# A change to a kernel

A Trainium2 kernel in raw Bass. Each change is traced through the code before it is run; then its result is given, and at the end why.

## The inputs

From the reference program:

~~~python
D_MODEL = 1024
BATCH = 1
SEQ = 512
DEPTH = 1
MIX_WIDTH = D_MODEL
HEAD_DIM = 64
NSA_HEADS = 8
NSA_KV_GROUPS = 2
HEADS_PER_GROUP = NSA_HEADS // NSA_KV_GROUPS
NSA_WIDTH = NSA_HEADS * HEAD_DIM
KV_WIDTH = NSA_KV_GROUPS * HEAD_DIM
CONV_WIDTH = MIX_WIDTH - NSA_WIDTH
CONV_GROUPS = CONV_WIDTH // HEAD_DIM
CONV_K = 3
CMP_STRIDE = 16
CMP_BLOCK = 2 * CMP_STRIDE
CMP_HIDDEN = 128
SLC_BLOCK = 64
SLC_TOPK = 8
WINDOW = 256
Q_BLOCK = 64
FORCE_BONUS = 1.0e4
N_BUCKETS = 32
MAX_DISTANCE = 128
MEM_HEADS = 4
MEM_HEAD_DIM = 64
MEM_WIDTH = MEM_HEADS * MEM_HEAD_DIM
MEM_LEN = 256
FFN_HIDDEN = -(-8 * D_MODEL // (3 * 256)) * 256
RMS_EPS = 1e-6
NEG_INF = -1e30
IN_SIZES = (NSA_WIDTH,) + (KV_WIDTH,) * 6 + (3 * NSA_HEADS,) + (CONV_WIDTH,) * 3
IN_WIDTH = sum(IN_SIZES)
IN_SPLITS = tuple(int(s) for s in np.cumsum(IN_SIZES)[:-1])
CHUNK = 64
LEFT_CHUNKS = 8
A_HEADS = 8
A_HEAD_DIM = 64
A_WIDTH = A_HEADS * A_HEAD_DIM
REL_CLIP = 128
B_HEADS = 4
B_HEAD_DIM = 128
def setup_inputs(seed=0):
    out = dict(first_inputs(seed))
    for name, value in second_inputs(seed + 1).items():
        if name != "x":
            out[name + "_2"] = value
    return out
def setup_inputs(seed=0):
    import zlib
    import numpy as np
    out = dict(_drawn_inputs(seed))
    spreads = {}
    factors = {'b_ada_2': 6.157,
     'norm1_g_2': 8.0,
     'conv_w_2': 4.907,
     'conv_b_2': 64.0,
     'b_igate_2': 64.0,
     'b_fgate_2': 5.329,
     'rel_bias_2': 8.0,
     'mlstm_norm_g_2': 22.005,
     'norm2_g_2': 8.0,
     'final_g_2': 7.875}
    for name, (base, spread) in spreads.items():
        noise = np.random.default_rng([zlib.crc32(name.encode()), seed]).standard_normal(out[name].shape)
        drawn = base * np.exp(spread * noise) if base else spread * noise
        out[name] = __import__('jax').numpy.asarray(drawn.astype(out[name].dtype))
    for name, factor in factors.items():
        out[name] = (out[name] * factor).astype(out[name].dtype)
    return out
~~~

## The kernel

This version passes the check below. Parts that the changes do not touch are left out, as marked.

~~~python
from contextlib import ExitStack
import math
import numpy as np
import concourse.bass as bass
from concourse import mybir
F32 = mybir.dt.float32
F32R = mybir.dt.float32r
U32 = mybir.dt.uint32
ALU = mybir.AluOpType
ACT = mybir.ActivationFunctionType
AX = mybir.AxisListType
P = 128
T = 512
NT = T // P
D = 1024
KD = D // P
NH, HD = 8, 64
# ... lines 18 to 23 left out
RING = 4
ARENA = 28400
PH = 8
TOPK = 16
# ... lines 28 to 39 stand in the diff
BIG = 1e30
QS = -0.125
SMALL = {}
def small_columns():
    at = 0
# ... lines 45 to 75 left out
def weight_stream(i):
# ... lines 77 to 85 left out
    for w in (i["cmp_k_w1"][0], i["cmp_v_w1"][0]):
        one = w.reshape(4, 8, HD, P).transpose(0, 2, 1, 3).reshape(4, HD, 1024)
# ... lines 88 to 108 left out
    ab = np.concatenate([tile_k(i["w_branch_a_2"][0]), tile_k(i["w_branch_b_2"][0])], axis=2)
    for m in range(KD):
        out += [ga[m:m + 1], ab[m:m + 1], gb[m:m + 1]]
    out.append(tile_k(i["w_out_2"][0]))
    out.append(tile_k(i["w_peer_q_2"][0]))
    keys = i["peer_sub_keys_2"][0].reshape(2, 8, P, P)
# ... lines 115 to 121 stand in the diff
KINDS = ("S" * 24 + "R" * 8 + "S" * (8 + 8) + "SSAAA" * 4 + "SSAA" * (KF - 4) + "S" * 24
         + "S" * (8 + 8 + 2 + 4 + 4 + 4) + "SSS" * KD + "S" * (8 + 16) + "RR")
def buckets(n):
    large = 16 + np.floor(np.log(np.maximum(n, 1) / 16) / math.log(8) * 16 + 1e-9).astype(np.int64)
    return np.where(n < 16, n, np.minimum(large, 31))
def spread(table, index, keep):
    out = np.full((table.shape[0],) + index.shape, -BIG, np.float32)
    out[:, keep] = table[:, index[keep]]
    return np.moveaxis(out, 0, 1).reshape(P, -1)
# ... lines 131 to 141 left out
def smalls(i):
# ... lines 143 to 150 left out
    a["w2k"] = np.concatenate([w2k, none, none, w2k], axis=1)
    a["w2v"] = i["cmp_v_w2"][0]
    return np.concatenate([a[n] for n in SMALL], axis=1)
def build(nc, weights, x_in, mem_in, smalls_in, consts_in, sel_in, win_in, cmp_in, band_in, out):
    ctx = ExitStack()
    with ctx:
        def sb(name, shape, dt=F32):
# ... lines 158 to 165 stand in the diff
        h_base = nc.sbuf_base + -nc.sbuf_base % 32
        hT = sb("hT", [P, 2 * KD, T])
        small = sb("small", [P, N_SMALL])
        const = sb("const", [P, N_CONST])
        sq = sb("sq", [P, 2, T])
        rms = sb("rms", [P, T])
        full = sb("full", [P, T])
        rstd = sb("rstd", [P, T])
        mod = sb("mod", [P, 48])
# ... lines 175 to 181 stand in the diff
            assert first + n <= ARENA, (first, dims)
            v = arena[:, first:first + n]
            names = " ".join("abcd"[:len(dims)])
            return v if len(dims) == 1 else v.rearrange(
                f"p ({names}) -> p {names}", **{"abcd"[k]: dims[k] for k in range(len(dims))})
# ... lines 187 to 208 left out
        def split(name, base, first, *dims):
            return nc.alloc_sbuf_tensor_at(name, [P] + list(dims), F32R, offset=base + 4 * first)
        h_split = split("h_split", h_base, 0, 2, KD, T)
# ... lines 212 to 237 left out
        rows = at(26048, 4, T)
# ... lines 239 to 253 left out
        chosen = kept[:, :, 0:3 * P]
        expd = kept[:, :, 3 * P:4 * P]
        s_top = at(16384, 16, TOPK)
        i_topf = at(16640, 16, TOPK)
        best = at(16896, PH, TOPK)
        a_f = at(17024, PH, TOPK)
        b_f = at(17152, PH, TOPK)
        gsum = at(17280, 2, NT, PH)
        i_top = at(17344, 16, TOPK).bitcast(U32)
# ... lines 263 to 279 stand in the diff
        rowmask = const[:, C_ROW:C_ROW + 1]
        def sm(name, k=0, n=1, rows=P):
            a = SMALL[name][0] + k
            return small[0:rows, a:a + n]
# ... lines 284 to 288 left out
        tile_loaded = [sem(f"tile_loaded{n}") for n in range(RING)]
# ... lines 290 to 337 left out
        x3_ready = sem("x3_ready")
# ... lines 339 to 359 left out
        score_out = sem("score_out")
        best_ready = sem("best_ready")
        best_exp = sem("best_exp")
# ... lines 363 to 370 stand in the diff
        g_loaded = [sem("gates_loaded0"), sem("gates_loaded1")]
        w_hi_ready = sem("w_hi_ready")
        w_lo_ready = sem("w_lo_ready")
        expert_done = sem("expert_tile_done")
        gelu_ready = sem("gelu_ready")
        act_stored = [sem(f"act_stored{n}") for n in range(2)]
        act_loaded = [sem(f"act_loaded{n}") for n in range(AS)]
        weighed_ready = sem("weighed_ready")
        p_hi_ready = sem("p_hi_ready")
        p_lo_ready = sem("p_lo_ready")
# ... lines 381 to 428 left out
            return i // NH + 1
        def wait(eng, semaphore, value):
            if not isinstance(value, int) or value > 0:
# ... lines 432 to 442 stand in the diff
                sp.dma_start(ring[:, slot, :], weights[n]).then_inc(tile_loaded[slot], 16)
            sp.wait_ge(x_loaded, 16 * KD)
            for n in range(BEFORE):
# ... lines 446 to 498 stand in the diff
            sp.wait_ge(out_stored, 16 * KD)
        @block.gpsimd
        def _(pool):
            def negate(biases_):
                for b in biases_:
                    v = b.rearrange("p a b -> p (a b)") if len(b.shape) == 3 else b.rearrange("p a b c -> p (a b c)")
                    nc.gpsimd.tensor_scalar(v, v, -1.0, None, ALU.mult).then_inc(bias_negated, 1)
            def add_square(idx, k):
# ... lines 507 to 515 left out
                nc.gpsimd.tensor_tensor(rms[:, :], before, sq[:, n % 2, :], ALU.add).then_inc(sq_summed, 1)
            count = 0
            for n, kind in enumerate(KINDS):
# ... lines 519 to 525 left out
                nc.gpsimd.tensor_tensor(w_split[:, (count - 1) % 2, 1, :], ring[:, n % RING, :],
                                        w_split[:, (count - 1) % 2, 0, :], ALU.subtract).then_inc(w_ready, 1)
                for idx, name in POOLED.items():
# ... lines 529 to 541 stand in the diff
            def link(ins, n=[0]):
                n[0] += 1
                ins.then_inc(act_chain, 1)
                act_e.wait_ge(act_chain, n[0])
            for k in range(KD):
                act_e.dma_start(xT[:, k, :], x_in[k]).then_inc(x_loaded, 16)
# ... lines 548 to 555 left out
            def root(idx, width, free=T):
                act_e.wait_ge(sq_summed, norm_base[idx + 1])
                wait(act_e, normed, plain_norms[idx])
                wait(act_e, low_ready, splits_before(idx))
                a.activation(rms[:, 0:free], bank[7][:, 0:free], ACT.Sqrt, bias=eps[:, 0:1],
                             scale=1.0 / width).then_inc(rms_ready, 1)
            def norm(idx, src, width, free=T, ready=None):
                for k in range(NORMS[idx]):
                    if ready:
                        act_e.wait_ge(*ready(k))
                    square(idx, k, src, free)
                root(idx, width, free)
# ... lines 568 to 798 left out
            for m in range(KD):
                j = first["branch"] + 4 * m
                for g in range(2):
# ... lines 802 to 804 left out
                    wait(act_e, full_ready, split_base["y2"] + m if m else 0)
# ... lines 806 to 809 left out
            for k in range(KD):
                weight_high(first["w_out2"] + k)
                act_e.wait_ge(*taken(first["w_out2"] + k))
                square(9, k, lambda k: xT[:, k, :])
            root(9, D)
            highs(9, h_split, shift=lambda k: mod[:, 24 + k:25 + k])
            for k in range(16):
                take(first["pq"] + k, pq[:, k, :])
            for n in range(4 * NT):
                t, q = divmod(n, 4)
# ... lines 820 to 895 stand in the diff
            chain = [0]
            def link(ins):
                chain[0] += 1
                ins.then_inc(dve_chain, 1)
                dve.wait_ge(dve_chain, chain[0])
# ... lines 901 to 905 left out
            def value(name, k, make, free=T):
                n = split_base[name] + k
                wait(dve, low_ready, n - 1)
                make(k, whole(n)[:, 0:free]).then_inc(full_ready, 1)
            def low(name, k, dst, free=T, shift=None):
                n = split_base[name] + k
                dve.wait_ge(high_ready, n + 1)
                if shift is not None:
                    v.scalar_tensor_tensor(out=dst(1), in0=whole(n)[:, 0:free], scalar=shift(k), in1=dst(0),
                                           op0=ALU.add, op1=ALU.subtract).then_inc(low_ready, 1)
# ... lines 916 to 923 left out
            def norm(idx, src, dst, gain, free=T, shift=None, add=False):
                dve.wait_ge(rms_ready, idx + 1)
                link(v.reciprocal(rstd[:, 0:free], rms[:, 0:free]))
                if idx in split_base:
                    def one(k, out_):
                        return v.scalar_tensor_tensor(out=out_, in0=src(k), scalar=gain(k), in1=rstd[:, 0:free],
                                                      op0=ALU.mult, op1=ALU.mult)
                    split_all(idx, one, dst, free, shift)
                    return
                for k in range(NORMS[idx]):
                    one = v.scalar_tensor_tensor(out=src(k) if add else dst(k), in0=src(k), scalar=gain(k),
                                                 in1=rstd[:, 0:free], op0=ALU.mult, op1=ALU.mult)
                    if add:
                        link(one)
                        v.tensor_tensor(dst(k), dst(k), src(k), ALU.add).then_inc(normed, 1)
                    else:
                        one.then_inc(normed, 1)
            def leave(group, heads, col, where, gate=None, adds=None):
# ... lines 942 to 951 left out
                part = full[:, 0:heads * HD].rearrange("p (h d) -> p h d", h=heads)
# ... lines 953 to 981 left out
            for kv in range(2):
                for half in range(2):
                    one = v.tensor_tensor(placed[:, 2 * kv + half, :].rearrange("p (n j) -> p n j", j=16),
# ... lines 985 to 1123 left out
            for i in range(BH * NT + 1):
# ... lines 1125 to 1142 left out
                if i >= 1 and (i - 1) % NT == NT - 1:
                    h = (i - 1) // NT
                    dve.wait_ge(lpv_done, h + 1)
                    for t in range(NT):
# ... lines 1147 to 1152 left out
                        v.tensor_scalar(hb_tok[:, t, h * P:(h + 1) * P], o[:, 0:P], d, None,
                                        ALU.mult).then_inc(lnum_out, 1)
# ... lines 1155 to 1161 left out
            v.tensor_reduce(den[:, 0:16], hsq.rearrange("p t (h d) -> p (t h) d", h=BH), AX.X, ALU.add).then_inc(hb_sq, 1)
            dve.wait_ge(hb_rms, 1)
            link(v.reciprocal(den[:, 0:16], den[:, 16:32]))
            for n in range(16):
                t, h = divmod(n, BH)
                o = hb_tok[:, t, h * P:(h + 1) * P]
                v.tensor_scalar(o, o, den[:, n:n + 1], None, ALU.mult).then_inc(hb_ready, 1)
# ... lines 1169 to 1173 left out
            for m in range(KD):
                j = first["branch"] + 4 * m
                for g in range(2):
                    dve.wait_ge(evac_act, taken(j + 3 * g)[1])
                    dve.wait_ge(proj_done, j + g + 2)
                    v.tensor_tensor(gate_ab[:, 2 + g, :], bank[bank_of[j + 1 + g]][:, :], gate_ab[:, g, :],
                                    ALU.mult).then_inc(evac_dve, 1)
# ... lines 1181 to 1185 left out
            for k in range(8):
                j = first["w_out2"] + k
                dve.wait_ge(proj_done, j + 1)
                v.scalar_tensor_tensor(out=xT[:, k, :], in0=bank[bank_of[j]][:, :], scalar=mod[:, 16 + k:17 + k],
                                       in1=xT[:, k, :], op0=ALU.mult, op1=ALU.add).then_inc(evac_dve, 1)
            dve.wait_ge(evac_dve, taken(first["w_out2"] + 7)[1])
            norm(9, lambda k: xT[:, k, :], lambda part, k: h_split[:, part, k, :], lambda k: gmod[:, 8 + k:9 + k],
                 shift=lambda k: mod[:, 24 + k:25 + k])
            def each(n, op):
# ... lines 1195 to 1242 stand in the diff
                one = v.tensor_reduce(gsum[:, 0, t, :], by_head(expd[:, t]), AX.X, ALU.add)
# ... lines 1244 to 1299 stand in the diff
        @block.tensor
        def _(pe):
            mm = nc.tensor.matmul
# ... lines 1303 to 1306 left out
            def weight():
                n = tile[0]
                tile[0] += 1
                if KINDS[n] == "R":
                    pe.wait_ge(tile_loaded[n % RING], 16 * (n // RING + 1))
# ... lines 1312 to 1325 left out
            def norm(idx, free=T):
                for k in range(NORMS[idx]):
                    square_sum(idx, k, free)
            def sum_over_partitions(idx):
                pe.wait_ge(sq_summed, norm_base[idx] + KD - 1)
                pe.wait_ge(rms_ready, idx)
                mm(bank[7][:, :], ones, rms[:, :], start=True, stop=True).then_inc(sq_summed, 1)
# ... lines 1333 to 1345 left out
            def products(out_, w, x, start=True, stop=True):
                product(out_, w[0], x[0], start=start, stop=False)
                product(out_, w[0], x[1], start=False, stop=False)
                return product(out_, w[1], x[0], start=False, stop=stop, last=stop)
# ... lines 1350 to 1390 left out
            def attend(u0, g0, units, per, q, k, blocks, head, vals):
                def scores(i):
# ... lines 1393 to 1395 left out
                    mm(bank[S_BANK[u % 4]][:, 0:P * blocks(i)], q(i), k(i), start=True, stop=True).then_inc(qk_done, 1)
# ... lines 1397 to 1414 left out
                for pair in range(units // 2 + 2):
# ... lines 1416 to 1418 left out
                    for half in range(2):
                        if pair >= 2:
                            values(2 * (pair - 2) + half)
                        if 1 <= pair <= units // 2:
# ... lines 1423 to 1431 stand in the diff
                    if c >= 2:
                        pe.wait_ge(free, base + c - 1)
                    for t in range(NT):
                        last = nc.tensor.transpose(bank[2 + c % 2][:, t * P:(t + 1) * P],
                                                   src[:, t, c * P:(c + 1) * P], ident)
# ... lines 1437 to 1443 left out
            for kv in range(2):
                for j in range(32):
# ... lines 1446 to 1448 left out
                    for g in range(2):
                        rows_ = slice(g * HD, (g + 1) * HD)
# ... lines 1451 to 1669 left out
            for t in range(NT):
                for q in range(4):
                    if t:
                        pe.wait_ge(score_out, 4 * (t - 1) + q + 1)
                    for j in range(4 * q, 4 * q + 4):
                        last = product(bank[2 + q][:, (j % 4) * P:(j % 4 + 1) * P], pq[:, j, t * P:(t + 1) * P],
                                       keys[j // 8][:, (j % 8) * P:(j % 8 + 1) * P], start=True, stop=True,
# ... lines 1677 to 1730 stand in the diff
    import concourse.bacc as _bacc
    from concourse import mybir as _mybir
# ... lines 1733 to 1751 left out
~~~

## The check

Each version is built for the chip and then run in the instruction-level simulator with its race detector on. The run must end, and the outputs must be finite and agree with the reference within bounds. A version can fail by a data race, a semaphore race, a deadlock, NaN or inf, wrong values, a read of memory that it has not written, or a refusal by the build. The simulator fills memory that was never written with NaN and refuses most reads of bytes that still belong to an earlier tile.

## Change 1, to the kernel above

~~~diff
--- before.py
+++ after.py
@@ -28,12 +28,17 @@
 NE = 128
 JB = 8
 NB = NE // JB
-CHOICE = 7
-SPREAD = 8
-QUADS = (4, 3, 3, 3, 3, 0, 0, 0)
-TB = T // SPREAD
+CHOICE = 11
+TD = T - P
+ND = NT - 1
+SPREAD = 4
+QUADS = (5, 4, 4, 4, 4, 3, 0, 0)
+TB = TD // SPREAD
 GT = 16
 HOT = 16
+HB = 8
+PICKS = 128
+GR = 7
 AS = 4
 PS = 4
 EPS = 1e-6
@@ -115,7 +120,8 @@
     out.append(keys.transpose(0, 3, 1, 2).reshape(2, P, 1024))
     u = i["peer_u_2"][0].reshape(P, P, KD, P).transpose(1, 3, 2, 0).reshape(P, P, 1024)
     v = i["peer_v_2"][0].reshape(P, P, D).transpose(1, 0, 2)
-    out += [u, v]
+    rows = i["peer_u_2"][0].reshape(P, P, D).transpose(1, 0, 2)
+    out += [u, v, rows]
     return np.concatenate(out, axis=0)
 ADA = [3] * 4 + [2] * (KF - 4)
 ADA_AT = [sum(ADA[:m]) for m in range(KF + 1)]
@@ -158,8 +164,8 @@
             return ctx.enter_context(nc.sbuf_tensor(name, shape, dt))
         def sem(name):
             return ctx.enter_context(nc.semaphore(name))
-        gates_dram = nc.dram_tensor("gates_spread", (NB, P, T, JB), F32, kind="Internal").ap()
-        acts_dram = nc.dram_tensor("expert_acts", (NE, P, T), F32, kind="Internal").ap()
+        gates_dram = nc.dram_tensor("gates_spread", (NB, P, TD, JB), F32, kind="Internal").ap()
+        acts_dram = nc.dram_tensor("expert_acts", (NE, P, TD), F32, kind="Internal").ap()
         ring = sb("ring", [P, RING, D])
         xT = sb("xT", [P, KD, T])
         w_split = sb("weight_split", [P, 2, 2, D], F32R)
@@ -175,7 +181,10 @@
         condT = sb("condT", [P, 8])
         gmod = sb("gmod", [P, 16])
         eps = sb("eps", [P, 2])
+        if (nc.sbuf_base + -nc.sbuf_base % 32) % 64:
+            sb("up_to_a_line", [P, 8])
         arena_base = nc.sbuf_base + -nc.sbuf_base % 32
+        assert arena_base % 64 == 0
         arena = sb("arena", [P, ARENA])
         def at(first, *dims):
             n = int(np.prod(dims))
@@ -263,17 +272,26 @@
         c_top = at(17600, PH, TOPK).bitcast(U32)
         c_hi = at(17728, PH, TOPK).bitcast(U32)
         c_lo = at(17856, PH, TOPK).bitcast(U32)
-        chosenT = at(17984, 3, T)
-        cur = at(19520, 3, TB)
+        chosenT = at(17984, 3, TD)
+        row_of = at(19136, 2, PICKS)
+        row_at = at(19392, 2, PICKS).bitcast(U32)
+        dots = at(19648, PICKS)
+        gate0 = at(19776, PICKS)
+        coef = at(19904, PICKS)
+        gathered_rows = at(21056, GR, D)
         hot1 = at(0, HOT, P)
         hot2 = at(2048, HOT, P)
         stage = at(4096, 2, NB, GT * JB)
-        act = at(19800, 2, T)
-        gblk = at(0, 2, T, JB)
-        act_in = at(8192, AS, T)
-        weighed = at(10240, 2, T)
-        p_split = split("weighted_split", arena_base, 11264, PS, 2, T)
-        bank = [ctx.enter_context(nc.psum_tensor(f"bank{n}", [P, T], F32)) for n in range(8)]
+        act = at(20096, 2, TD)
+        gblk = at(0, 2, TD, JB)
+        act_in = at(8192, AS, TD)
+        weighed = at(10240, 2, TD)
+        p_split = split("weighted_split", arena_base, 11264, PS, 2, TD)
+        peer_tok = at(0, NT, D)
+        bank = [ctx.enter_context(nc.psum_tensor(f"bank{n}", [P, T], F32)) for n in range(6)]
+        wide = ctx.enter_context(nc.psum_tensor("bank6_and_7", [P, 2 * T], F32))
+        bank += [wide[:, 0:T], wide[:, T:2 * T]]
+        OUT_BANK = ((2, 3, 4), (5, 0, 1))
         ident = const[:, C_ID:C_ID + P]
         ones = const[:, C_ONE:C_ONE + P]
         iota = const[:, C_IOTA:C_IOTA + P]
@@ -363,8 +381,17 @@
         chosen_ready = sem("chosen_ready")
         chosen_turned = sem("chosen_turned")
         chosen_out = sem("chosen_out")
-        cur_ready = sem("cur_ready")
-        hot_ready = sem("hot_ready")
+        rows_ready = sem("rows_of_picks_ready")
+        x_rows = sem("x_rows_in_bank")
+        gathered = [sem(f"rows_gathered{n}") for n in range(GR)]
+        gather_used = sem("gathered_rows_used")
+        dots_gelu = sem("dots_gelu")
+        acc_copied = sem("gathered_sum_copied")
+        half_done = sem("first_half_done")
+        peer_copied = sem("peer_out_copied")
+        peer_turned = sem("peer_out_turned")
+        column_ready = sem("one_hot_column_ready")
+        hot_ready = sem("one_hot_batch_ready")
         hot_used = sem("hot_used")
         staged = sem("staged")
         stored = [sem("gates_stored0"), sem("gates_stored1")]
@@ -432,11 +459,33 @@
                 eng.wait_ge(semaphore, value)
         block = ctx.enter_context(nc.Block())
         n_tiles = weights.shape[0]
-        BEFORE = n_tiles - 2 * NE
+        BEFORE = n_tiles - 3 * NE
         assert BEFORE == len(KINDS)
         def freed(n):
             kind = KINDS[n]
             return {"S": w_ready, "R": raw_used, "A": ada_used}[kind], KINDS[:n + 1].count(kind)
+        TOP_DOTS = 60
+        SPREAD_DOTS = (PICKS - TOP_DOTS) // SPREAD
+        FIRST_SPREAD = (CHOICE + 1) * JB
+        AXPY_FROM = 4
+        def dots_by_batch(batch):
+            done, b = divmod(batch, TB // HB)
+            return TOP_DOTS + done * SPREAD_DOTS + -(-(b + 1) * SPREAD_DOTS // (TB // HB))
+        def axpys_by(e):
+            return min(max((e - AXPY_FROM + 1) * 14 // 13, 0), PICKS)
+        def gather_after(j):
+            if j < GR:
+                return 20 + j // 2
+            n = j - GR
+            if n < TOP_DOTS:
+                return 20 + (n + 1) * 5 // 4 + 2
+            if n < PICKS:
+                done, r = divmod(n - TOP_DOTS, SPREAD_DOTS)
+                return FIRST_SPREAD + JB * done + r * 4 // SPREAD_DOTS + 1
+            e = 0
+            while axpys_by(e) < n - PICKS + 1:
+                e += 1
+            return NE + e + 2
         @block.sync
         def _(sp):
             def load(n, slot):
@@ -446,53 +495,39 @@
                 if n >= RING:
                     sp.wait_ge(*freed(n - RING))
                 load(n, n % RING)
-            def tile(e, i=0, used=None):
-                sp.wait_ge(*(used or (w_lo_ready, i * JB + (e - RING + 1))))
-                load(i * JB + (BEFORE + e), (BEFORE + e) % RING)
-            def hidden(e, i=0):
-                sp.wait_ge(gelu_ready, i * JB + (e + 1))
-                sp.dma_start(acts_dram[i * JB + e], act[:, e % 2, :]).then_inc(act_stored[e % 2], 16)
-            def act_back(e, i=0):
-                wait(sp, weighed_ready, i * (2 * JB) + (e - AS + 1))
-                sp.dma_start(act_in[:, e % AS, :], acts_dram[i * (2 * JB) + e]).then_inc(act_loaded[e % AS], 16)
-            def gates(b, i=0):
-                wait(sp, weighed_ready, i * (2 * JB) + (b - 1) * JB)
-                sp.dma_start(gblk[:, b % 2], gates_dram[i * 2 + b]).then_inc(g_loaded[b % 2], 16)
+            def tile(e):
+                sp.wait_ge(*(freed(BEFORE + e - RING) if e < RING else (w_lo_ready, e - RING + 1)))
+                load(BEFORE + e, (BEFORE + e) % RING)
+            def hidden(e):
+                sp.wait_ge(gelu_ready, e + 1)
+                sp.dma_start(acts_dram[e], act[:, e % 2, :]).then_inc(act_stored[e % 2], 16)
+            def act_back(e):
+                wait(sp, weighed_ready, e - AS + 1)
+                sp.dma_start(act_in[:, e % AS, :], acts_dram[e]).then_inc(act_loaded[e % AS], 16)
+            def gates(b):
+                wait(sp, weighed_ready, (b - 1) * JB)
+                sp.dma_start(gblk[:, b % 2], gates_dram[b]).then_inc(g_loaded[b % 2], 16)
             for e in range(RING):
-                tile(e, used=freed(BEFORE + e - RING))
-            with sp.Fori(0, NB - 1) as i:
-                for e in range(JB):
-                    hidden(e, i)
-                    tile(e + RING, i)
-            for e in range(JB):
-                if e == JB - 2:
+                tile(e)
+            for e in range(NE):
+                if e == NE - 2:
                     for n in range(2):
-                        sp.wait_ge(stored[n], 16 * (T // GT // 2))
-                    sp.wait_ge(hot_used, T)
+                        sp.wait_ge(stored[n], 16 * (TD // GT // 2))
+                    sp.wait_ge(hot_used, TD)
                     gates(0)
                     for first_ in range(AS - 1):
                         act_back(first_)
-                hidden(NE - JB + e)
-                tile(NE - JB + e + RING)
+                hidden(e)
+                tile(e + RING)
             for n in range(2):
                 sp.wait_ge(act_stored[n], 16 * (NE // 2))
-            def second(b, i=0, last=False):
-                if not last:
-                    gates(b + 1, i)
-                for j in range(JB):
-                    e = b * JB + j
-                    if not last or j < JB - AS + 1:
-                        act_back(e + AS - 1, i)
-                    if not last or j < JB - RING:
-                        sp.wait_ge(w_lo_ready, i * (2 * JB) + (NE + e + 1))
-                        load(i * (2 * JB) + (BEFORE + NE + RING + e), (BEFORE + e) % RING)
-            second(0)
-            second(1)
-            with sp.Fori(0, NB // 2 - 2) as i:
-                second(2, i)
-                second(3, i)
-            second(NB - 2)
-            second(NB - 1, last=True)
+            for e in range(NE):
+                if e % JB == 0 and e + JB < NE:
+                    gates(e // JB + 1)
+                if e + AS - 1 < NE:
+                    act_back(e + AS - 1)
+                if e + RING < NE:
+                    tile(NE + e + RING)
             for k in range(KD):
                 sp.wait_ge(normed, plain_norms[10] + k + 1)
                 sp.dma_start(out[k], hT[:, k, :]).then_inc(out_stored, 16)
@@ -529,13 +564,25 @@
                     for k in range(1, KD):
                         if tile_of[first[name] + k] + 2 == count:
                             add_square(idx, k)
-            def split_low(e, i=0):
-                pool.wait_ge(w_hi_ready, i * JB + (e + 1))
+            def split_low(e):
+                pool.wait_ge(w_hi_ready, e + 1)
                 nc.gpsimd.tensor_tensor(w_split[:, e % 2, 1, :], ring[:, (BEFORE + e) % RING, :],
                                         w_split[:, e % 2, 0, :], ALU.subtract).then_inc(w_lo_ready, 1)
-            with pool.Fori(0, 2 * NE // JB) as i:
-                for e in range(JB):
-                    split_low(e, i)
+            expert_rows = weights.rearrange("n p d -> (n p) d")
+            def gather(j):
+                if j == 0:
+                    pool.wait_ge(rows_ready, 1)
+                wait(pool, gather_used, j - GR + 1)
+                pick = row_at[:, j // PICKS, j % PICKS:j % PICKS + 1]
+                nc.gpsimd.indirect_dma_start(gathered_rows[:, j % GR, :], None, expert_rows,
+                                             bass.IndirectOffsetOnAxis(ap=pick, axis=0)).then_inc(gathered[j % GR], 16)
+            issued = 0
+            for e in range(2 * NE):
+                split_low(e)
+                while issued < 2 * PICKS and gather_after(issued) <= e:
+                    gather(issued)
+                    issued += 1
+            assert issued == 2 * PICKS
         @block.scalar
         def _(act_e):
             a = nc.scalar
@@ -820,76 +867,67 @@
                 act_e.wait_ge(score_done, n + 1)
                 a.activation(s_all[:, t, 4 * q:4 * q + 4, :], bank[2 + q].rearrange("p (a b) -> p a b", a=4),
                              ACT.Copy).then_inc(score_out, 1)
-            def split_high(e, i=0, step=JB):
+            def split_high(e):
                 n = BEFORE + e
-                act_e.wait_ge(tile_loaded[n % RING], i * (16 * step // RING) + 16 * (n // RING + 1))
-                wait(act_e, expert_done, i * step + (e - 1))
+                act_e.wait_ge(tile_loaded[n % RING], 16 * (n // RING + 1))
+                wait(act_e, expert_done, e - 1)
                 a.activation(w_split[:, e % 2, 0, :], ring[:, n % RING, :], ACT.Copy).then_inc(w_hi_ready, 1)
-            def gelu(e, i=0):
-                act_e.wait_ge(expert_done, i * JB + (e + 1))
-                wait(act_e, act_stored[e % 2], i * (16 * JB // 2) + 16 * (e // 2))
-                a.activation(act[:, e % 2, :], bank[e % 2][:, :], ACT.Gelu_apprx_tanh).then_inc(gelu_ready, 1)
+            def gelu(e):
+                act_e.wait_ge(expert_done, e + 1)
+                wait(act_e, act_stored[e % 2], 16 * (e // 2))
+                a.activation(act[:, e % 2, :], bank[e % 2][:, 0:TD], ACT.Gelu_apprx_tanh).then_inc(gelu_ready, 1)
+            def stage_gates(n):
+                half, q = n // 4 % 2, n % 4
+                act_e.wait_ge(hot_used, 4 * n + 4)
+                if q == 0:
+                    wait(act_e, stored[half], 16 * (n // 8))
+                a.activation(
+                    stage[:, half].rearrange("p b (t j) -> p b t j", t=GT)[:, :, 4 * q:4 * q + 4, :].rearrange(
+                        "p b t j -> p t b j"),
+                    bank[2 + n % 3][:, :].rearrange("p (t b j) -> p t b j", t=4, j=JB), ACT.Copy).then_inc(staged, 1)
+                if q == 3:
+                    act_e.wait_ge(staged, n + 1)
+                    act_e.dma_start(
+                        gates_dram.rearrange("b p t j -> p b (t j)")[:, :, n // 4 * GT * JB:(n // 4 + 1) * GT * JB],
+                        stage[:, half]).then_inc(stored[half], 16)
             act_e.wait_ge(w_used, KINDS.count("S"))
             split_high(0)
             split_high(1)
-            for e in range(JB):
+            for e in range(NE):
                 split_high(e + 2)
                 gelu(e)
-            with act_e.Fori(0, CHOICE - 1) as i:
-                for e in range(JB, 2 * JB):
-                    split_high(e + 2, i)
-                    gelu(e, i)
-            for e in range(CHOICE * JB, (CHOICE + 1) * JB):
-                split_high(e + 2)
-                gelu(e)
-                if e == CHOICE * JB:
+                if e == CHOICE * JB + 2:
                     act_e.wait_ge(best_ready, 1)
                     a.activation(expd, expd, ACT.Exp).then_inc(best_exp, 1)
-            def stage_gates(n, i=0):
-                half, q = n // 4 % 2, n % 4
-                act_e.wait_ge(hot_used, i * (TB) + 4 * n + 4)
-                if q == 0:
-                    wait(act_e, stored[half], i * (16 * TB // GT // 2) + 16 * (n // 8))
-                a.activation(
-                    stage[:, half].rearrange("p b (t j) -> p b t j", t=GT)[:, :, 4 * q:4 * q + 4, :].rearrange(
-                        "p b t j -> p t b j"),
-                    bank[2 + n % 4][:, :].rearrange("p (t b j) -> p t b j", t=4, j=JB), ACT.Copy).then_inc(staged, 1)
-                if q == 3:
-                    act_e.wait_ge(staged, i * (TB // 4) + n + 1)
-                    act_e.dma_start(
-                        gates_dram.rearrange("b p t j -> p b (t j)")[
-                            :, :, bass.ds(i * (TB * JB) + n // 4 * GT * JB, GT * JB)],
-                        stage[:, half]).then_inc(stored[half], 16)
-            def spread_block(i):
-                for j in range(JB):
-                    e = (CHOICE + 1) * JB + j
-                    split_high(e + 2, i)
-                    gelu(e, i)
+                if e >= FIRST_SPREAD:
+                    done, j = divmod(e - FIRST_SPREAD, JB)
                     for n in range(sum(QUADS[:j]), sum(QUADS[:j + 1])):
-                        stage_gates(n, i)
-            spread_block(0)
-            with act_e.Fori(1, SPREAD) as i:
-                spread_block(i)
-            def weighted_high(e, i=0):
-                act_e.wait_ge(weighed_ready, i * (2 * JB) + e + 1)
+                        stage_gates(done * (TB // 4) + n)
+            def weighted_high(e):
+                act_e.wait_ge(weighed_ready, e + 1)
                 if e >= PS:
-                    act_e.wait_ge(expert_done, i * (2 * JB) + NE + e - PS + 1)
+                    act_e.wait_ge(expert_done, NE + e - PS + 1)
                 a.activation(p_split[:, e % PS, 0, :], weighed[:, e % 2, :], ACT.Copy).then_inc(p_hi_ready, 1)
-            def second(b, i=0):
-                for e in range(b * JB, (b + 1) * JB):
-                    if e >= 2:
-                        split_high(NE + e, i, 2 * JB)
-                    if e + 1 < NE:
-                        weighted_high(e + 1, i)
             weighted_high(0)
-            for b in range(2):
-                second(b)
-            with act_e.Fori(0, NB // 2 - 2) as i:
-                second(2, i)
-                second(3, i)
-            for b in range(NB - 2, NB):
-                second(b)
-            norm(10, lambda k: xT[:, k, :], D, ready=lambda k: (x3_ready, min(k + 2, KD)))
+            for e in range(NE):
+                if e >= 2:
+                    split_high(NE + e)
+                if e + 1 < NE:
+                    weighted_high(e + 1)
+                if e == AXPY_FROM - 3:
+                    act_e.wait_ge(gather_used, PICKS)
+                    a.activation(dots, dots, ACT.Gelu_apprx_tanh).then_inc(dots_gelu, 1)
+            act_e.wait_ge(gather_used, 2 * PICKS)
+            a.activation(peer_tok[:, 0, :], wide[:, :], ACT.Copy).then_inc(acc_copied, 1)
+            for c in range(2):
+                if c == 0:
+                    act_e.wait_ge(half_done, 1)
+                else:
+                    act_e.wait_ge(expert_done, 2 * NE)
+                for t in range(ND):
+                    a.activation(peer_tok[:, 1 + t, c * T:(c + 1) * T], bank[OUT_BANK[c][t]][:, :],
+                                 ACT.Copy).then_inc(peer_copied, 1)
+            norm(10, lambda k: xT[:, k, :], D, ready=lambda k: (x3_ready, k + 1))
         @block.vector
         def _(dve):
             v = nc.vector
@@ -1195,48 +1233,86 @@
                 for g in range(n):
                     one = op(g)
                 link(one)
+            def dot(j):
+                if j == 0:
+                    dve.wait_ge(x_rows, 1)
+                dve.wait_ge(gathered[j % GR], 16 * (j // GR + 1))
+                rows_ = gathered_rows[:, j % GR, :]
+                v.tensor_tensor_reduce(rows_, rows_, wide[:, :], 1.0, 0.0, ALU.mult, ALU.add,
+                                       dots[:, j:j + 1]).then_inc(gather_used, 1)
+            dotted = [0]
+            def dots_to(n):
+                while dotted[0] < n:
+                    dot(dotted[0])
+                    dotted[0] += 1
+            def between(t):
+                if t and dotted[0] < TOP_DOTS // ND * t:
+                    dots_to(dotted[0] + 1)
             dve.wait_ge(score_out, 4 * NT)
             for t in range(NT):
                 each(16, lambda g: v.max(s_top[:, g, 0:8], s_all[:, t, g, :]))
+                between(t)
                 each(16, lambda g: v.max_index(i_top[:, g, 0:8], s_top[:, g, 0:8], s_all[:, t, g, :]))
+                between(t)
                 each(16, lambda g: v.match_replace(s_left[:, g, :], s_top[:, g, 0:8], s_all[:, t, g, :], -3.0e38))
+                between(t)
                 each(16, lambda g: v.max(s_top[:, g, 8:16], s_left[:, g, :]))
+                between(t)
                 each(16, lambda g: v.max_index(i_top[:, g, 8:16], s_top[:, g, 8:16], s_left[:, g, :]))
+                between(t)
                 tops = s_top.rearrange("p (h b) k -> p h b k", b=2)
                 shape = [P, PH, TOPK, TOPK]
                 for h in range(PH):
                     one = v.tensor_tensor(cand[:, h], tops[:, h, 0, :].unsqueeze(2).to_broadcast([P, TOPK, TOPK]),
                                           tops[:, h, 1, :].unsqueeze(1).to_broadcast([P, TOPK, TOPK]), ALU.add)
                 link(one)
+                between(t)
                 flat = lambda c, h: c[:, h].rearrange("p a b -> p (a b)")
                 each(PH, lambda h: v.max(best[:, h, 0:8], flat(cand, h)))
+                between(t)
                 each(PH, lambda h: v.max_index(c_top[:, h, 0:8], best[:, h, 0:8], flat(cand, h)))
+                between(t)
                 each(PH, lambda h: v.match_replace(flat(cand_left, h), best[:, h, 0:8], flat(cand, h), -3.0e38))
+                between(t)
                 each(PH, lambda h: v.max(best[:, h, 8:16], flat(cand_left, h)))
+                between(t)
                 each(PH, lambda h: v.max_index(c_top[:, h, 8:16], best[:, h, 8:16], flat(cand_left, h)))
+                between(t)
                 link(v.tensor_tensor(expd[:, t].rearrange("p (h k) -> p h k", h=PH), best,
                                      best[:, :, 0:1].to_broadcast([P, PH, TOPK]), ALU.subtract))
+                between(t)
                 v.tensor_scalar(c_hi, c_top, 4, None, ALU.logical_shift_right)
                 link(v.tensor_scalar(c_lo, c_top, 15, None, ALU.bitwise_and))
                 v.tensor_copy(a_f, c_hi)
                 v.tensor_copy(b_f, c_lo)
                 link(v.tensor_copy(i_topf, i_top))
+                between(t)
                 for half, rank in ((0, a_f), (1, b_f)):
                     for h in range(PH):
                         one = v.tensor_tensor(eqs[:, h], rank[:, h, :].unsqueeze(2).to_broadcast([P, TOPK, TOPK]),
                                               iota[:, 0:TOPK].unsqueeze(1).to_broadcast([P, TOPK, TOPK]), ALU.is_equal)
                     link(one)
+                    between(t)
                     for h in range(PH):
                         one = v.tensor_tensor(eqs[:, h], eqs[:, h],
                                               i_topf[:, 2 * h + half, :].unsqueeze(1).to_broadcast([P, TOPK, TOPK]),
                                               ALU.mult)
                     link(one)
+                    between(t)
                     one = v.tensor_reduce(chosen[:, t, half * P:(half + 1) * P],
                                           eqs.rearrange("p h k a -> p (h k) a"), AX.X, ALU.add)
                     if t == NT - 1 and half:
                         one.then_inc(best_ready, 1)
                     else:
                         link(one)
+                    between(t)
+                if t == 0:
+                    for n, base in enumerate((BEFORE + 2 * NE, BEFORE + NE)):
+                        link(v.tensor_scalar(row_of[:, n, :], chosen[:, 0, P:2 * P], float(P), float(base * P),
+                                             ALU.mult, ALU.add))
+                        link(v.tensor_tensor(row_of[:, n, :], row_of[:, n, :], chosen[:, 0, 0:P], ALU.add))
+                    v.tensor_copy(row_at, row_of).then_inc(rows_ready, 1)
+            dots_to(TOP_DOTS)
             dve.wait_ge(best_exp, 1)
             by_head = lambda a: a.rearrange("p (h k) -> p h k", h=PH)
             for t in range(NT):
@@ -1244,56 +1320,71 @@
             link(one)
             link(v.reciprocal(gsum[:, 1], gsum[:, 0]))
             for t in range(NT):
-                v.tensor_tensor(by_head(chosen[:, t, 2 * P:3 * P]), by_head(expd[:, t]),
-                                gsum[:, 1, t, :].unsqueeze(2).to_broadcast([P, PH, TOPK]),
-                                ALU.mult).then_inc(chosen_ready, 1)
-            for t in range(NT):
+                gates_ = chosen[:, t, 2 * P:3 * P] if t else gate0
+                one = v.tensor_tensor(by_head(gates_), by_head(expd[:, t]),
+                                      gsum[:, 1, t, :].unsqueeze(2).to_broadcast([P, PH, TOPK]), ALU.mult)
+                if t:
+                    one.then_inc(chosen_ready, 1)
+                else:
+                    link(one)
+            v.tensor_copy(bank[5][:, 0:P], iota)
+            for t in range(ND):
                 dve.wait_ge(chosen_turned, t + 1)
                 v.tensor_copy(chosenT[:, :, t * P:(t + 1) * P],
-                              bank[4 + t % 2][:, 0:3 * P].rearrange("p (a b) -> p a b", a=3)).then_inc(chosen_out, 1)
-            dve.wait_ge(chosen_out, NT)
-            def one_hots(i):
-                many = TB
-                wait(dve, hot_ready, i * (2 * many))
-                v.tensor_copy(cur, chosenT[:, :, bass.ds(i * many, many)]).then_inc(cur_ready, 1)
-                dve.wait_ge(cur_ready, i + 1)
-                for t in range(many):
-                    wait(dve, hot_used, i * many + t - HOT + 1)
-                    v.tensor_scalar(hot1[:, t % HOT, :], iota, cur[:, 0, t:t + 1], None,
-                                    ALU.is_equal).then_inc(hot_ready, 1)
-                    v.tensor_scalar(hot2[:, t % HOT, :], iota, cur[:, 1, t:t + 1], cur[:, 2, t:t + 1],
-                                    ALU.is_equal, ALU.mult).then_inc(hot_ready, 1)
-            one_hots(0)
-            with dve.Fori(1, SPREAD) as i:
-                one_hots(i)
-            def weigh(e, i=0):
+                              bank[2 + t][:, 0:3 * P].rearrange("p (a b) -> p a b", a=3)).then_inc(chosen_out, 1)
+            dve.wait_ge(chosen_out, ND)
+            whole_batch = [P, HB, P]
+            places = bank[5][:, 0:P].unsqueeze(1).to_broadcast(whole_batch)
+            for batch in range(TD // HB):
+                slot = slice(batch % 2 * HB, (batch % 2 + 1) * HB)
+                row, column, gate = (chosenT[:, n, batch * HB:(batch + 1) * HB].unsqueeze(2).to_broadcast(whole_batch)
+                                     for n in range(3))
+                wait(dve, hot_used, HB * (batch - 1))
+                wait(dve, hot_ready, batch - 1)
+                v.tensor_tensor(hot2[:, slot, :], places, column, ALU.is_equal).then_inc(column_ready, 1)
+                v.tensor_tensor(hot1[:, slot, :], places, row, ALU.is_equal)
+                dve.wait_ge(column_ready, batch + 1)
+                v.tensor_tensor(hot2[:, slot, :], hot2[:, slot, :], gate, ALU.mult).then_inc(hot_ready, 1)
+                dots_to(dots_by_batch(batch))
+            dots_to(PICKS)
+            def axpy(j):
+                n = PICKS + j
+                dve.wait_ge(gathered[n % GR], 16 * (n // GR + 1))
+                rows_ = gathered_rows[:, n % GR, :]
+                if j == 0:
+                    v.tensor_scalar(wide[:, :], rows_, coef[:, 0:1], None, ALU.mult).then_inc(gather_used, 1)
+                    return
+                dve.wait_ge(gather_used, n)
+                v.scalar_tensor_tensor(out=wide[:, :], in0=rows_, scalar=coef[:, j:j + 1], in1=wide[:, :],
+                                       op0=ALU.mult, op1=ALU.add).then_inc(gather_used, 1)
+            def weigh(e):
                 b, j = divmod(e, JB)
                 if j == 0:
-                    dve.wait_ge(g_loaded[b % 2], i * 16 + 16 * (b // 2 + 1))
-                dve.wait_ge(act_loaded[e % AS], i * (16 * 2 * JB // AS) + 16 * (e // AS + 1))
-                wait(dve, p_lo_ready, i * (2 * JB) + e - 1)
+                    dve.wait_ge(g_loaded[b % 2], 16 * (b // 2 + 1))
+                dve.wait_ge(act_loaded[e % AS], 16 * (e // AS + 1))
+                wait(dve, p_lo_ready, e - 1)
                 v.tensor_tensor(weighed[:, e % 2, :], act_in[:, e % AS, :], gblk[:, b % 2, :, j],
                                 ALU.mult).then_inc(weighed_ready, 1)
-            def weighted_low(e, i=0):
-                dve.wait_ge(p_hi_ready, i * (2 * JB) + e + 1)
+            def weighted_low(e):
+                dve.wait_ge(p_hi_ready, e + 1)
                 v.tensor_tensor(p_split[:, e % PS, 1, :], weighed[:, e % 2, :], p_split[:, e % PS, 0, :],
                                 ALU.subtract).then_inc(p_lo_ready, 1)
-            def second(b, i=0):
-                for e in range(b * JB, (b + 1) * JB):
-                    if e + 1 < NE:
-                        weigh(e + 1, i)
-                    weighted_low(e, i)
             weigh(0)
-            for b in range(2):
-                second(b)
-            with dve.Fori(0, NB // 2 - 2) as i:
-                second(2, i)
-                second(3, i)
-            for b in range(NB - 2, NB):
-                second(b)
-            dve.wait_ge(expert_done, 2 * NE)
-            for k in (7, 0, 1, 2, 3, 4, 5, 6):
-                v.scalar_tensor_tensor(out=xT[:, k, :], in0=bank[k][:, :], scalar=mod[:, 40 + k:41 + k],
+            summed = 0
+            for e in range(NE):
+                if e + 1 < NE:
+                    weigh(e + 1)
+                weighted_low(e)
+                if e == AXPY_FROM - 1:
+                    dve.wait_ge(dots_gelu, 1)
+                    link(v.tensor_tensor(coef, dots, gate0, ALU.mult))
+                while summed < axpys_by(e):
+                    axpy(summed)
+                    summed += 1
+            assert summed == PICKS
+            for k in range(KD):
+                dve.wait_ge(peer_turned, k + 1)
+                v.scalar_tensor_tensor(out=xT[:, k, :], in0=bank[2 + k % 2][:, :], scalar=mod[:, 40 + k:41 + k],
                                        in1=xT[:, k, :], op0=ALU.mult, op1=ALU.add).then_inc(x3_ready, 1)
             dve.wait_ge(x3_ready, KD)
             norm(10, lambda k: xT[:, k, :], lambda k: hT[:, k, :], lambda k: sm("final_g", k))
@@ -1423,9 +1514,9 @@
                             turn_prob(2 * (pair - 1) + half)
             def turn_chosen(t):
                 pe.wait_ge(chosen_ready, t + 1)
-                wait(pe, chosen_out, t - 1)
                 for n in range(3):
-                    last = nc.tensor.transpose(bank[4 + t % 2][:, n * P:(n + 1) * P], chosen[:, t, n * P:(n + 1) * P], ident)
+                    last = nc.tensor.transpose(bank[2 + t][:, n * P:(n + 1) * P],
+                                               chosen[:, 1 + t, n * P:(n + 1) * P], ident)
                 last.then_inc(chosen_turned, 1)
             def turn(count, src, free, base):
                 for c in range(count):
@@ -1677,54 +1768,61 @@
                                        last=(j % 4 == 3))
                     last.then_inc(score_done, 1)
             release(2, raw_used)
-            def up(e, i=0):
-                wait(pe, gelu_ready, i * JB + e - 1)
-                pe.wait_ge(w_lo_ready, i * JB + e + 1)
+            for k in range(KD):
+                for part in range(2):
+                    last = mm(wide[:, k * P:(k + 1) * P], h_split[:, part, k, 0:P].bitcast(F32), ident,
+                              start=(part == 0), stop=(part == 1))
+            last.then_inc(x_rows, 1)
+            def up(e):
+                wait(pe, gelu_ready, e - 1)
+                pe.wait_ge(w_lo_ready, e + 1)
                 for k in range(KD):
                     w = [w_split[:, e % 2, part, k * P:(k + 1) * P] for part in range(2)]
-                    x = [h_split[:, part, k, :] for part in range(2)]
-                    last = products(bank[e % 2][:, :], w, x, k == 0, k == KD - 1)
+                    x = [h_split[:, part, k, P:T] for part in range(2)]
+                    last = products(bank[e % 2][:, 0:TD], w, x, k == 0, k == KD - 1)
                 last.then_inc(expert_done, 1)
-            for e in range(JB):
+            def spread(n):
+                wait(pe, staged, n - 2)
+                if n % (HB // 4) == 0:
+                    pe.wait_ge(hot_ready, n * 4 // HB + 1)
+                for t in range(4 * n, 4 * n + 4):
+                    mm(bank[2 + n % 3][:, (t % 4) * P:(t % 4 + 1) * P], hot1[:, t % HOT, :], hot2[:, t % HOT, :],
+                       start=True, stop=True).then_inc(hot_used, 1)
+            for e in range(NE):
                 up(e)
-            with pe.Fori(0, CHOICE - 1) as i:
-                for e in range(JB, 2 * JB):
-                    up(e, i)
-            for e in range(CHOICE * JB, (CHOICE + 1) * JB):
-                up(e)
-            for t in range(NT):
-                turn_chosen(t)
-            def spread(n, i):
-                wait(pe, staged, i * (TB // 4) + n - 3)
-                for t in range(4 * n, 4 * n + 4):
-                    pe.wait_ge(hot_ready, i * (2 * TB) + 2 * (t + 1))
-                    mm(bank[2 + n % 4][:, (t % 4) * P:(t % 4 + 1) * P], hot1[:, t % HOT, :], hot2[:, t % HOT, :],
-                       start=True, stop=True).then_inc(hot_used, 1)
-            def spread_block(i):
-                for j in range(JB):
-                    up((CHOICE + 1) * JB + j, i)
+                if e == FIRST_SPREAD - 1:
+                    for t in range(ND):
+                        turn_chosen(t)
+                    pe.wait_ge(chosen_out, ND)
+                if e >= FIRST_SPREAD:
+                    done, j = divmod(e - FIRST_SPREAD, JB)
                     for n in range(sum(QUADS[:j]), sum(QUADS[:j + 1])):
-                        spread(n, i)
-            spread_block(0)
-            with pe.Fori(1, SPREAD) as i:
-                spread_block(i)
-            def down(e, i=0):
-                pe.wait_ge(w_lo_ready, i * (2 * JB) + NE + e + 1)
-                pe.wait_ge(p_lo_ready, i * (2 * JB) + e + 1)
-                for k in (2, 3, 4, 5, 6, 7, 0, 1):
-                    if e == 0 and k == 0:
-                        pe.wait_ge(gelu_ready, NE)
-                    last = products(bank[k][:, :], [w_split[:, e % 2, part, k * P:(k + 1) * P] for part in range(2)],
-                                    [p_split[:, e % PS, part, :] for part in range(2)], e == 0, e == NE - 1)
+                        spread(done * (TB // 4) + n)
+            def down(e):
+                pe.wait_ge(w_lo_ready, NE + e + 1)
+                pe.wait_ge(p_lo_ready, e + 1)
+                for c in range(2):
+                    w = [w_split[:, e % 2, part, c * T:(c + 1) * T] for part in range(2)]
+                    for t in range(ND):
+                        if e == 0 and c == 1 and t == 1:
+                            pe.wait_ge(gelu_ready, NE)
+                        p = [p_split[:, e % PS, part, t * P:(t + 1) * P] for part in range(2)]
+                        last = products(bank[OUT_BANK[c][t]][:, :], p, w, e == 0, e == NE - 1)
+                    if e == NE - 1 and c == 0:
+                        last.then_inc(half_done, 1)
                 last.then_inc(expert_done, 1)
-            pe.wait_ge(staged, T // 4)
-            for e in range(2 * JB):
+            pe.wait_ge(staged, TD // 4)
+            for e in range(NE):
                 down(e)
-            with pe.Fori(0, NB // 2 - 2) as i:
-                for e in range(2 * JB, 4 * JB):
-                    down(e, i)
-            for e in range(NE - 2 * JB, NE):
-                down(e)
+            pe.wait_ge(acc_copied, 1)
+            for k in range(KD):
+                if k % 4 == 0:
+                    pe.wait_ge(peer_copied, 3 + 3 * (k // 4))
+                if k >= 2:
+                    pe.wait_ge(x3_ready, k - 1)
+                for t in range(NT):
+                    last = nc.tensor.transpose(bank[2 + k % 2][:, t * P:(t + 1) * P], peer_tok[:, t, k * P:(k + 1) * P], ident)
+                last.then_inc(peer_turned, 1)
             norm(10)
 def kernel(**inputs):
     import numpy as _np
~~~

### Trace

1. Hunks in order.
- Constants: CHOICE 11, TD 384, ND 3, SPREAD 4, TB 96, HB 8, PICKS 128, GR 7; QUADS sums to 24.
- weight_stream appends 128 "rows" tiles.
- gates_dram and acts_dram shrink to TD tokens.
- Arena aligned to 64 bytes.
- New views row_of, row_at, dots, gate0, coef, gathered_rows, peer_tok; act moves to 20096; banks 6 and 7 become one tensor `wide` [P,1024]; OUT_BANK added.
- New semaphores; BEFORE = n_tiles - 3*NE; schedule helpers.
- SP: loops unrolled.
- Pool: indirect gathers between the split_low calls.
- ScalarE: unrolled; gelu on dots; copies into peer_tok.
- VectorE: dot, row indices, batched one-hots from an iota in bank[5], axpy into wide, final add from banks 2 and 3.
- TensorE: turn_chosen on banks 2+t; 16 matmuls fill wide; up, spread, down reshaped; final transposes.

2. Arena, in floats. chosenT 17984..19136, row_of ..19392, row_at ..19648, dots ..19776, gate0 ..19904, coef ..20032, act 20096..20864, gathered_rows 21056+7168 = 28224 ≤ 28400. p_split ends at 11264+3072 = 14336. The lines placing pq, keys, s_all and kept are left out, so an overlap with gathered_rows cannot be judged. PSUM: six banks plus two make eight.

3. Filling wide. The new lines are `mm(wide[:, k * P:(k + 1) * P], h_split[:, part, k, 0:P].bitcast(F32), ident, start=(part == 0), stop=(part == 1))`. Trip k=0 writes columns 0..127 of bank 6 with start, then adds the low part. Trip k=1 starts again in bank 6. The Trainium skill, "PSUM — Partial Sum Buffer", says a first matmul clears the written-bits of the bank and not the data; group 0 is finished, so columns 0..127 survive. k=4..7 land in bank 7, and each output lies in one bank. The earlier reader of bank 7 is root(9), whose result h_split and the pq matmuls depend on. VectorE waits `x_rows` at dot(0). The read is ordered.

4. Row indices. The gate tile gates_dram[b, p, t, j] has p from the hot1 column (chosen[0:P]) and expert tile b*8+j from the hot2 column (chosen[P:2P]). The flat row is (base + second)*128 + first, which `row_of` computes, with base BEFORE+256 for u rows and BEFORE+128 for v rows. With BEFORE in the low hundreds the values stay far under 2^24. The reduce that writes chosen[:, 0, 128:256] is linked, since t is not NT-1. Indices agree.

5. Gather ring and dots. gather(j) waits `gather_used` ≥ j-6 before reusing slot j%7: gather(7) needs dot(0), which read and wrote slot 0. Is there a cycle through Pool? gather(66) has n=59 and is issued after e = 20+75+2 = 97, needing dot 59, which needs gather(59), issued after e = 20+66+2 = 88. turn_chosen follows up(95) and needs chosen_ready, after dot 59 and best_exp at e=90. Then gather(67) (n=60) follows e=97 and needs dot 60, run after batch 0, where dots_by_batch(0) = 62 needs gathers 60 and 61 (e=89, 90). split_low(98) follows, and up(98) needs that. For block 1, dots_by_batch(12) = 79 needs gather(78): n=71, r=11, e = 96+2+1 = 99, issued before the block at 104. Last: gather(127), n=120, done 3, r=9, e=123; it waits for dot 120, reached at batch 42 (111+10 = 121), which needs hot_used ≥ 328, spread(81) after up(121). No cycle appears.

6. axpy schedule. gather(135) has n=128, axpys_by(4) = 1, so it follows e = 134 and needs axpy(0), run at VectorE e=4. gather(255): n-128+1 = 121 needs (e-3)*14//13 ≥ 121, e=116, issued after 246 ≤ 255; axpy(127) runs at e=122 (119*14//13 = 128). gather(255) waits for axpy(120), which VectorE runs at e=116, ahead of e=122. axpy(0) overwrites wide after `dots_gelu`, itself after `gather_used` ≥ 128, so all dots have read wide. Both asserts hold.

7. Spread counts. TB//4 = 24 = sum(QUADS); four blocks give 96 quads, 384 tokens. stored[n] reaches 16*12 with 24 stores of 16 tokens. spread(n) waits staged ≥ n-2, freeing bank 2+n%3. Batch b waits hot_used ≥ 8(b-1), the readers of the same slot. hot1 is written between two incrementing instructions of one VectorE queue and PE waits `hot_ready` on the later multiply; that is covered by the in-order queue.

8. The iota copy. `v.tensor_copy(bank[5][:, 0:P], iota)` carries no increment. Its earlier users, the score copies, are covered by `score_out` ≥ 16. The first reader is `v.tensor_tensor(hot2[:, slot, :], places, column, ALU.is_equal)` on the same engine. Between them stand three chosenT copies and `dve.wait_ge(chosen_out, ND)`, which waits for a later VectorE instruction to complete. The Trainium skill, "VectorE: DVE Perf Modes", warns that a same-engine read after write is unsafe without a semaphore or an intervening op; both are present. One PSUM input only, fp32 write: legal. down(0) overwrites bank 5 after `staged` ≥ 96, downstream of the last one-hots.

9. Legality of dot. `v.tensor_tensor_reduce(rows_, rows_, wide[:, :], ...)` takes one PSUM input across two banks, in place on SBUF, fp32 accumulator. The Trainium skill, "Advanced Engine Details and Errata", allows several PSUM banks in one instruction on trn2. No other engine touches banks 6 or 7 meanwhile. axpy has one PSUM tensor input and an SBUF pointer scalar; coef is linked.

10. The tail. peer_tok spans 0..4096, over gblk (0..6144). ScalarE writes peer_tok[:, 0] (0..1024) after weighted_high(127), which waited weighed_ready ≥ 128, so every gblk read is complete. With c=0 it copies banks 2, 3, 4 after `half_done` while PE writes 5, 0, 1: distinct banks. Transpose k=0 waits acc_copied and peer_copied ≥ 3, then writes bank 2; k=1 writes bank 3, also copied. k=2 waits x3_ready ≥ 1, the reader of bank 2; k=4 waits peer_copied ≥ 6. PE's norm(10) writes bank 7 after ScalarE squares that follow the wide copy. down(0) waits gelu_ready ≥ 128 before bank 0.

11. SP reads of acts_dram. act_back(0..2) at e=126 reads tiles stored at e=0..2; hidden(125) waited gelu_ready ≥ 126, and gelu(125) and gelu(124) waited act_stored for earlier stores. gates(0) writes 0..3072 over the one-hots after hot_used ≥ 384. act_in at 8192 starts past stage (4096..8192). turn_chosen writes banks 2..4 after chosen_ready, downstream of score_out.

12. Weighing. No unordered access, cycle or illegal operand follows from the printed lines. The riskiest new access is the iota copy into bank[5], with no increment of its own, closed by `dve.wait_ge(chosen_out, ND)`; next is the gather ring, closed by `wait(pool, gather_used, j - GR + 1)`. The remaining risk lies in left-out arena offsets and in the build's handling of the fully unrolled streams and new instruction forms. The forecast is a pass.

Verdict before the run: it passes the check (chance of passing: 62 in 100).

### Result

The version passed the check. It also gave the right result on a Trainium2 chip.

## Why change 1 passed

A near version read memory that it had not written, or went out of bounds:

~~~text
RuntimeError: Attempt to read data for sbuf tensor hT (id: 9) accessed memory that's potentially conflicting with
  - h_split_49 (line 219, 
~~~

From that version to this one:

~~~diff
--- before.py
+++ after.py
@@ -1771,5 +1771,5 @@
             for k in range(KD):
                 for part in range(2):
-                    last = mm(wide[:, k * P:(k + 1) * P], hT[:, part * KD + k, 0:P], ident,
+                    last = mm(wide[:, k * P:(k + 1) * P], h_split[:, part, k, 0:P].bitcast(F32), ident,
                               start=(part == 0), stop=(part == 1))
             last.then_inc(x_rows, 1)
~~~

The riskiest new read is the TensorE pass that turns the first 128 tokens into `wide`. The bytes it needs carry two names: `hT = sb("hT", [P, 2 * KD, T])` and `h_split = split("h_split", h_base, 0, 2, KD, T)`, placed at `h_base`, where hT begins. Each covers 16 × 512 floats, so `hT[:, part * KD + k, 0:P]` and `h_split[:, part, k, 0:P]` address the same bytes.

Norm 9 writes them under the second name: `highs(9, h_split, ...)` on ScalarE and `lambda part, k: h_split[:, part, k, :]` on VectorE. The rule, shown here by the message, is that the simulator refuses most reads through one tensor of bytes that another tensor wrote last. The near version read through hT and stopped with "sbuf tensor hT ... potentially conflicting with h_split_49". This version reads `h_split[:, part, k, 0:P].bitcast(F32)`, which keeps the writer's name and changes only the dtype.

The read is also ordered: the pq projections consume all of h_split earlier on TensorE (those lines are left out). The near version on a chip is not run; the addresses are equal, so it would likely have read the same values.

The trace in hindsight. Steps 3 to 10 carried the pass, but no step asked under which name the bytes read in step 3 were written. Step 5 miscounts in "spread(81) after up(121)": spread(81) is quad 81 - 72 = 9 of the last block, the running sums of QUADS are 5, 9, 13, so it falls at j = 2 and follows up(122). There is still no cycle, since up(122) needs split_low(122), which Pool issues before gather(127). Steps 2 and 12 rested on left-out offsets; the result settles those, and the two-bank PSUM operand.

To carry over. When a change adds a read of SBUF bytes that two tensors alias, such as an F32 tensor and an F32R tensor placed at the same offset, check which name wrote them last and that the read uses that name, with a bitcast if the dtype differs.
